# A change to a kernel

A Trainium2 kernel in raw Bass. Each change is traced through the code before it is run; then its result is given, and at the end why.

## The inputs

From the reference program:

~~~python
D_MODEL = 1024
BATCH = 1
SEQ = 512
DEPTH = 2
GRID_W = 64
CTX_LEN = 256
HEAD_DIM = 64
N_Q_HEADS = 8
N_KV_HEADS = 2
Q_GROUP = N_Q_HEADS // N_KV_HEADS
ATTN_W = N_Q_HEADS * HEAD_DIM
KV_W = N_KV_HEADS * HEAD_DIM
POOL_WINDOWS = (2, 4, 8, 16)
N_POOL_GROUPS = len(POOL_WINDOWS)
POOL_W = D_MODEL // 2
POOL_GROUP_W = POOL_W // N_POOL_GROUPS
CONV_W = D_MODEL // 2
CONV_K = 31
N_BRANCHES = 3
Q_END = ATTN_W
K_END = Q_END + KV_W
V_END = K_END + KV_W
P_END = V_END + POOL_W
C_END = P_END + 2 * CONV_W
IN_W = C_END + N_BRANCHES * D_MODEL
D_FF = -(-8 * D_MODEL // (3 * 256)) * 256
Q_BLOCK = 128
ROPE_THETA = 10000.0
EPS = 1e-6
kernel_name = 'hybrid_gqa_pool_conformer_prefix_dit'
_drawn_inputs = setup_inputs
def setup_inputs(seed: int = 0) -> dict:
    key = jax.random.key(seed)
    ks = jax.random.split(key, 32)
    f32 = jnp.float32
    D = D_MODEL
    def nrm(k, shape, scale):
        return jax.random.normal(k, shape, f32) * scale
    return {
        'x': nrm(ks[0], (BATCH, SEQ, D), 1.0),
        'c': nrm(ks[1], (BATCH, D), 1.0),
        'ctx': nrm(ks[2], (BATCH, CTX_LEN, D), 1.0),
        'c_ctx': nrm(ks[3], (D,), 1.0),
        'w_ada': nrm(ks[4], (DEPTH, D, 6 * D), 0.5 * D ** -0.5),
        'b_ada': nrm(ks[5], (DEPTH, 6 * D), 0.01),
        'g_pre1': 1.0 + nrm(ks[6], (DEPTH, D), 0.05),
        'g_post1': 1.0 + nrm(ks[7], (DEPTH, D), 0.05),
        'g_pre2': 1.0 + nrm(ks[8], (DEPTH, D), 0.05),
        'g_post2': 1.0 + nrm(ks[9], (DEPTH, D), 0.05),
        'w_in': nrm(ks[10], (DEPTH, D, IN_W), D ** -0.5),
        'q_norm': 1.0 + nrm(ks[11], (DEPTH, HEAD_DIM), 0.05),
        'k_norm': 1.0 + nrm(ks[12], (DEPTH, HEAD_DIM), 0.05),
        'w_attn_o': nrm(ks[13], (DEPTH, ATTN_W, D), ATTN_W ** -0.5),
        'pool_w': nrm(ks[14], (DEPTH, N_POOL_GROUPS, POOL_GROUP_W, POOL_GROUP_W), POOL_GROUP_W ** -0.5),
        'pool_scale': 1.0 + nrm(ks[15], (DEPTH, POOL_W), 0.05),
        'w_pool_o': nrm(ks[16], (DEPTH, POOL_W, D), POOL_W ** -0.5),
        'conv_dw': nrm(ks[17], (DEPTH, CONV_K, CONV_W), CONV_K ** -0.5),
        'conv_b': nrm(ks[18], (DEPTH, CONV_W), 0.01),
        'conv_ln_g': 1.0 + nrm(ks[19], (DEPTH, CONV_W), 0.05),
        'conv_ln_b': nrm(ks[20], (DEPTH, CONV_W), 0.01),
        'w_conv_o': nrm(ks[21], (DEPTH, CONV_W, D), CONV_W ** -0.5),
        'w_out': nrm(ks[22], (DEPTH, D, D), D ** -0.5),
        'w_ffn_in': nrm(ks[23], (DEPTH, D, 2 * D_FF), D ** -0.5),
        'w_ffn_out': nrm(ks[24], (DEPTH, D_FF, D), D_FF ** -0.5),
    }
def setup_inputs(seed=0):
    import zlib
    import numpy as np
    out = dict(_drawn_inputs(seed))
    spreads = {}
    factors = {'ctx': 4.27,
     'b_ada': 2.752,
     'g_post1': 2.727,
     'g_post2': 2.798,
     'q_norm': 8.0,
     'k_norm': 8.0,
     'pool_scale': 3.311,
     'conv_b': 8.0,
     'conv_ln_g': 4.166,
     'conv_ln_b': 28.013}
    for name, (base, spread) in spreads.items():
        noise = np.random.default_rng([zlib.crc32(name.encode()), seed]).standard_normal(out[name].shape)
        drawn = base * np.exp(spread * noise) if base else spread * noise
        out[name] = __import__('jax').numpy.asarray(drawn.astype(out[name].dtype))
    for name, factor in factors.items():
        out[name] = (out[name] * factor).astype(out[name].dtype)
    return out
~~~

## The kernel

This version passes the check below. Parts that the changes do not touch are left out, as marked.

~~~python
from contextlib import ExitStack
import numpy as np
import concourse.bass as bass
from concourse import mybir
F32 = mybir.dt.float32
F32R = mybir.dt.float32r
ACT = mybir.ActivationFunctionType
ALU = mybir.AluOpType
AX = mybir.AxisListType
P = 128
D = 1024
KT = D // P
CTX, LAT = 256, 512
T = CTX + LAT
LAYERS = 2
HD = 64
HEADS = 8
KV = 2
EPS = 1e-6
BR = 4
# ... lines 21 to 24 left out
FT = D_FF // P
GROUPS = (8, 8, 6)
# ... lines 27 to 33 stand in the diff
    FF_IN.append(_s)
# ... lines 35 to 50 stand in the diff
V_QN, V_KN, V_PS, V_DW = 80, 81, 82, 86
V_CB = V_DW + BR * TAPS
V_LG, V_LB = V_CB + BR, V_CB + 2 * BR
# ... lines 54 to 56 left out
TT = T // P
# ... lines 58 to 60 left out
GC, GL = HALF, HALF + CTX + HALF
GW = GL + LAT + HALF
CW = GW - 2 * HALF
# ... lines 64 to 73 stand in the diff
    return 8
def build(nc, io, known):
    noted = {}
    class Tally:
        def __init__(self, name):
            self.name, self.sem, self.n = name, ctx.enter_context(nc.semaphore(name)), 0
            tallies[name] = self
        def up(self, *name):
            self.n += 1
            if name:
                assert name not in noted, name
                noted[name] = (self.name, self.n)
            return self.sem, 1
        def ago(self, back=0):
            return self.sem, max(self.n - back, 1)
    tallies = {}
    def seen(*name):
        if name not in known:
            assert not known, name
            return tallies["rounded"].sem, 1
        tally, value = known[name]
        return tallies[tally].sem, value
    ctx = ExitStack()
    with ctx:
# ... lines 98 to 107 left out
        x, pt0h, pt0l, cg, cacc, ct, ml = overlay(
            "region_x", 4 * BR * (GW + CW) + 32,
            [("x", [KT, T], F32)],
            [("pt0h", [6, LAT], F32R), ("pt0l", [6, LAT], F32R)],
            [("conv_in", [BR, GW], F32), ("conv_acc", [BR, CW], F32)],
            [("conv_norm", [BR, T], F32)],
            [("merged_l", [KT, T], F32R)])
        pt1h, pt1l, acc, ada_first = overlay(
            "region_acc", 4 * KT * T,
            [("pt1h", [6, LAT], F32R), ("pt1l", [6, LAT], F32R)],
            [("acc", [KT, T], F32)],
            [("ada_first", [ADA_SLOTS, KT * P], F32)])
# ... lines 120 to 134 left out
        hh, hl, y_tmp = overlay(
            "region_h", 2 * half,
            [("h_h", [KT, T], F32R), ("h_l", [KT, T], F32R)],
            [("y_tmp", [6, T], F32)])
        gsq, xgy, gsq_sum, xgy_sum = y_tmp[:, 0:2], y_tmp[:, 2:4], y_tmp[:, 4], y_tmp[:, 5]
# ... lines 140 to 142 left out
        t1, t2, t3 = (sb(n, [800]) for n in ("t1", "t2", "t3"))
# ... lines 144 to 148 left out
        gain = sb("gain", [LAYERS, 4, KT, 2])
# ... lines 150 to 152 left out
        ps = ctx.enter_context(nc.psum_tensor("ps", [P, 8, 512], F32))
        psf = ps[:].rearrange("p b n -> p (b n)")
        A = [psf[:, 0:1024], psf[:, 1024:2048]]
        B = psf[:, 2048:3072]
        O = psf[:, 3072:3584]
        DD = psf[:, 3584:4096]
        OD, ODs = psf[:, 3072:4096], (O, DD)
# ... lines 160 to 172 left out
        x_loaded = [sem(f"x_loaded{k}") for k in range(KT)]
        rounded, split, used = Tally("rounded"), sem("split"), sem("used")
        ada_sum = Tally("ada_sum")
        ada_dot = Tally("ada_dot")
        pe_done = Tally("pe_done")
        act_tmp = Tally("act_tmp")
        act_hi = Tally("act_hi")
        act_out = Tally("act_out")
        dve_tmp = Tally("dve_tmp")
# ... lines 182 to 187 left out
        def chunks(lo):
            return ([(0, CTX, 1)] if lo == 0 else []) + [(CTX, T, 0)]
        def at(w, c0, c1):
            return w[:, 256 + c0:256 + c1]
# ... lines 192 to 227 left out
        def key_rows(ap, unit):
            h, q0, nk, q, nq, b = unit
# ... lines 230 to 236 stand in the diff
            return ns[:, (0, 1, 4, 5)[k % 4]]
        def norm_tile(n):
# ... lines 239 to 277 left out
        def _(pool):
# ... lines 279 to 289 left out
            def x_times(ly, st, lo, j):
                x_old = xm if st == "post1" else x
                if st == "post1":
                    pool.wait_ge(x_loaded[j], 16 * (ly + 2))
                pool.wait_ge(*seen("gy", ly, st, j))
                if j >= 2:
                    pool.wait_ge(*seen("vadd", ly, st, j - 2))
                out = xgy[:, j % 2, lo:T] if j else xgy_sum[:, lo:T]
                nc.gpsimd.tensor_tensor(out, x_old[:, j, lo:T], acc[:, j, lo:T], ALU.mult).then_inc(
                    *pool_norm.up("xgy", ly, st, j))
            def add_x(ly, st, lo, k):
                x_old = xm if st == "post1" else x
                if st == "post1":
                    pool.wait_ge(x_loaded[k], 16 * (ly + 2))
                pool.wait_ge(*seen("rt", ly, st, k))
                nc.gpsimd.tensor_tensor(x[:, k, lo:T], x_old[:, k, lo:T], acc[:, k, lo:T], ALU.add).then_inc(
                    *pool_norm.up("x", ly, st, k))
# ... lines 307 to 318 left out
            for ly in range(LAYERS):
                lo = lo_of(ly)
                for j in range(KT):
# ... lines 322 to 329 stand in the diff
                    for j in range(KT):
# ... lines 331 to 340 stand in the diff
                    split_run(at_s, LAYERS * SLABS)
                    for k in pool_last:
                        add_x(ly, "post2", lo, k)
        @block.tensor
        def _(pe):
            last_use = {}
            def take(w, *name):
# ... lines 348 to 354 stand in the diff
                    pe.wait_ge(split, s + 1)
# ... lines 356 to 361 stand in the diff
                                    at(out, c0, c1), w[:, s % RING, b * P:(b + 1) * P], m[:, kt, c0:c1],
                                    start=(kt == 0 and n == 0), stop=(kt == n_k - 1 and n == 2))
                        kt += 1
                    ins.then_inc(used, 1)
            def gemm_pair(outs, slabs, k_ready, cols):
                n_k, kt = sum(nb for _, _, nb in slabs), 0
# ... lines 368 to 392 left out
                    ins = nc.tensor.matmul(at(B if w == "B" else OD, c0, c1), mat, src(c0, c1), start=True, stop=True)
                ins.then_inc(*pe_done.up(*name))
            def token_sums(src, lo, kind, start=True, stop=True):
                for t in range(lo // P, TT):
                    first, last = t == lo // P, t == TT - 1
                    ins = nc.tensor.matmul(token_sum(kind, TOK[kind] + t, 1), src[:, t * P:(t + 1) * P], ones[:, 0:1],
                                           start=start and first, stop=stop and last)
                return ins
# ... lines 401 to 406 left out
            def spread(lo, kind, *name, heads=1, w="B"):
# ... lines 408 to 413 left out
                        ins = nc.tensor.matmul(at(B if w == "B" else OD, t * P, (t + 1) * P)[h * rows:(h + 1) * rows],
                                               token_rs[:, c:c + 1].to_broadcast([P, rows]), ident,
                                               start=True, stop=True)
                ins.then_inc(*pe_done.up("spread", *name))
            def square_sum(ly, st, lo, k):
                pe.wait_ge(*seen("sq2", ly, st, k))
                ins = token_sums(square(k), lo, st, start=(k == 0), stop=(k == KT - 2))
                ins.then_inc(*pe_done.up("sqsum", ly, st, k))
                noted[("stat", ly, st)] = noted[("sqsum", ly, st, k)]
# ... lines 423 to 437 stand in the diff
                shift_tile(k)
                shift_tile(k + 1)
                square_sum(0, "pre1", 0, k)
            pe.wait_ge(*seen("free", "ada", 0, 0))
            for ly in range(LAYERS):
                s0 = ly * SLABS
                lo = lo_of(ly)
                cols, full = chunks(lo), chunks(0)
# ... lines 446 to 534 left out
                for j in range(1, BR):
                    s = s0 + S_CONV + 2 * j
                    take(0, "cgate", ly, j)
                    gemm(A[0], [(s, 8)], hh, hl, cols)
# ... lines 539 to 561 stand in the diff
                    if j == 4:
                        pe.wait_ge(*seen("cqsum", ly))
# ... lines 564 to 576 stand in the diff
                    for f in range(f0, f0 + nf):
                        s = s0 + FF_IN[g] + 2 * (f - f0)
# ... lines 579 to 586 left out
                        gemm(A[1], [(s + 1, 8)], hh, hl, cols)
                    s = s0 + FF_OUT[g]
# ... lines 589 to 595 stand in the diff
        def _(act):
            nxt = [0]
# ... lines 598 to 608 left out
            def result_of(s):
                rounds(s + RING - 1)
                act.wait_ge(used, s + 1)
# ... lines 612 to 622 left out
            def h_high(ly, st, lo, shift, store=False):
                late, tile = lows_of(ly, st), norm_tile if (ly, st) == (0, "pre1") else scaled_tile
                for k in range(KT):
# ... lines 626 to 635 left out
                    if k in late:
                        act.wait_ge(*act_tmp.ago())
                        ins = nc.scalar.activation(hh[:, k, lo:T], t[:, lo:T], ACT.Copy)
                    ins.then_inc(*act_hi.up("hh", ly, st, k))
            def y_squares(ly, st, lo, j, src, scale):
                if j >= 2:
                    act.wait_ge(*seen("yadd", ly, st, j - 2))
                nc.scalar.activation((t1, t2)[j % 2][:, lo:T] if j else t3[:, lo:T], src, ACT.Square,
                                     scale=scale).then_inc(*act_tmp.up("ysq", ly, st, j))
# ... lines 645 to 651 stand in the diff
                ins.then_inc(*act_out.up("gsq", ly, st, j))
            def y_gained(ly, st, lo, j, src, which):
                if st == "post2":
# ... lines 655 to 660 stand in the diff
                ins.then_inc(*act_tmp.up("gy", ly, st, j))
            act.dma_start(cvec[:], io["c"]).then_inc(const_loaded, 16)
            act.dma_start(vec[:], io["vec"]).then_inc(const_loaded, 16)
            act.dma_start(const[:], io["const"]).then_inc(const_loaded, 16)
            for k in range(KT):
                act.dma_start(x[:, k, :], io["x"][:, k, :]).then_inc(x_loaded[k], 16)
            act.wait_ge(const_loaded, 16 * 3)
            nc.scalar.activation(silu_c[:], cvec[:], ACT.Tanh, scale=0.5).then_inc(*act_tmp.up("ctanh"))
# ... lines 669 to 672 left out
            for ly in range(LAYERS):
                s0 = ly * SLABS
# ... lines 675 to 769 left out
                def branch(b):
                    for j in range(KT):
                        s = s0 + (S_P0, S_P2)[b // 2] + 2 * j
                        result_of(s)
                        if j >= 2:
                            act.wait_ge(*seen("free", "value", ly, b, j - 2))
                        tt = (t1, t3)[j % 2]
                        nc.scalar.activation(tt[:, lo:T], at(A[0], lo, T), ACT.Tanh, scale=0.5).then_inc(
                            *act_out.up("free", "gate", ly, b, j))
                        rounds(s + RING)
                        if b == 2:
                            act.wait_ge(*seen("macc", ly, j))
                            nc.scalar.activation(mh[:, j, lo:T], acc[:, j, lo:T], ACT.Copy).then_inc(
# ... lines 783 to 790 stand in the diff
                            u0 = UC if s else UL
# ... lines 792 to 798 stand in the diff
                            u0 = UC if s else UL
                            ins = nc.scalar.activation(dh[:, c0:c1], d[:, u0:u0 + c1 - c0], ACT.Copy)
                        ins.then_inc(*act_hi.up("dh", ly, g))
                    else:
                        nc.scalar.activation(yph[:, g, lo:T], at(A[1], lo, T), ACT.Copy,
                                             scale=vec[:, ly, V_PS + g:V_PS + g + 1]).then_inc(
                            *act_hi.up("yph", ly, g))
                def ln_y():
                    act.wait_ge(*seen("taps", ly))
                    for j in range(BR):
                        for c0, c1, s in cols:
                            src = 0 if s or ly else GL - GC
# ... lines 811 to 821 left out
                def ln_act(j):
# ... lines 823 to 825 left out
                    nc.scalar.activation(ct[:, j, lo:T], ct[:, j, lo:T], ACT.Identity,
                                         scale=vec[:, ly, V_LG + j:V_LG + j + 1],
                                         bias=vec[:, ly, V_LB + j:V_LB + j + 1]).then_inc(*act_tmp.up())
                    act.wait_ge(*act_tmp.ago())
                    nc.scalar.activation(cacc[:, 2 + j % 2, lo:T], ct[:, j, lo:T], ACT.Tanh,
                                         scale=0.5).then_inc(*act_tmp.up("cth", ly, j))
                    act.wait_ge(*seen("cm", ly, j))
# ... lines 833 to 845 stand in the diff
                        ln_sq()
                    elif j == 3:
# ... lines 848 to 852 left out
                act.wait_ge(used, s0 + S_OUT)
                for k in range(KT):
                    act.dma_start(xm[:, k, lo:T], (io["x"] if ly == 0 else io["xs"])[:, k, lo:T]).then_inc(
                        x_loaded[k], 16)
                for j in range(KT):
                    result_of(s0 + S_OUT + j)
                    if j == 0:
# ... lines 860 to 868 stand in the diff
                f0 = 0
                for g, nf in enumerate(GROUPS):
# ... lines 871 to 882 left out
                    for j in range(KT):
                        result_of(s0 + FF_OUT[g] + j)
                        if g == 0:
                            nc.scalar.activation(acc[:, j, lo:T], at(A[j % 2], lo, T), ACT.Copy).then_inc(
                                *act_out.up("free", "ffo", ly, g, j))
                        elif g == 2:
                            act.wait_ge(*seen("free", "ffo", ly, g, j))
                            y_squares(ly, "post2", lo, j, acc[:, j, lo:T], 1.0)
                            if ly == 0:
                                y_gain_squares(ly, "post2", lo, j, acc[:, j, lo:T], 3)
                            y_gained(ly, "post2", lo, j, acc[:, j, lo:T], 3)
                rounds(s0 + SLABS + RING - 1)
                root("post2", TT, ly, "post2")
                if ly:
                    for k in range(KT):
                        act.wait_ge(*seen("x", ly, "post2", k))
# ... lines 899 to 901 left out
        def _(dve):
            v = nc.vector
            def link(ins, tally, *name):
                ins.then_inc(*tally.up(*name))
                dve.wait_ge(*tally.ago())
            def variance(kind, first, cols, n, *name):
                dve.wait_ge(*seen("stat", *name))
                c = TOK[kind] + first
                buf = token_rs[:, c:c + cols]
                link(v.tensor_scalar(buf, token_sum(kind, c, cols), 1.0 / n, EPS, ALU.mult, ALU.add), dve_tmp)
                link(v.reciprocal(buf, buf), dve_tmp, "var", *name)
# ... lines 913 to 934 left out
            def y_add(ly, st, lo, j):
                dve.wait_ge(*seen("ysq", ly, st, j))
                if j:
                    v.tensor_tensor(t3[:, lo:T], t3[:, lo:T], (t1, t2)[j % 2][:, lo:T], ALU.add).then_inc(
                        *dve_tmp.up("yadd", ly, st, j))
# ... lines 940 to 947 stand in the diff
                    noted[("vadd", ly, st, 0)] = noted[("xgy", ly, st, 0)]
# ... lines 949 to 963 stand in the diff
                    dve.wait_ge(*seen("gy", ly, st, KT - 1))
                v.tensor_tensor(acc[:, k, lo:T], acc[:, k, lo:T], at(B, lo, T), ALU.mult).then_inc(
# ... lines 966 to 978 stand in the diff
                dve.wait_ge(*seen("stat", *nxt))
                r = token_rs[:, TOK[st] + t0:TOK[st] + TT]
                old, new = x_sq[:, 0, t0:TT], x_sq[:, 1, t0:TT]
                link(v.tensor_tensor(new, token_sum("gsq", TOK["gsq"] + t0, n), r, ALU.mult), dve_tmp)
                link(v.scalar_tensor_tensor(out=new, in0=token_sum("xgy", TOK["xgy"] + t0, n), scalar=2.0, in1=new,
                                            op0=ALU.mult, op1=ALU.add), dve_tmp)
                link(v.tensor_tensor(new, new, r, ALU.mult), dve_tmp)
                link(v.tensor_tensor(old, old, new, ALU.add), dve_tmp)
# ... lines 987 to 1006 stand in the diff
                    for c0, c1, s in chunks(lo):
                        ins = v.scalar_tensor_tensor(
                            out=scaled_tile(k)[:, c0:c1], in0=x[:, k, c0:c1],
# ... lines 1010 to 1019 stand in the diff
            def last_residual(ly, st, lo):
                for k in range(KT):
                    post_scale(ly, st, lo, k)
                    if k not in pool_last:
                        dve.wait_ge(*dve_tmp.ago())
                        v.tensor_tensor(x[:, k, lo:T], x[:, k, lo:T], acc[:, k, lo:T], ALU.add).then_inc(
                            *dve_tmp.up("x", ly, st, k))
            def modulation(ly, g):
                m = mod[:, ly, 8 * g:8 * g + 8, :]
                b = vec[:, ly, V_BADA + 8 * g:V_BADA + 8 * g + 8]
                first = ly == 0 and g == 0
                if first:
                    dve.wait_ge(*seen("ada", 8 * g + 7))
                src = DD[:, 0:16].rearrange("p (t s) -> p t s", s=2) if first else m
# ... lines 1034 to 1056 left out
            def ada_step(*step):
                if step not in ADA_STEPS:
                    return
                for k in (ADA_STEPS[step][0], ADA_STEPS[step][0] + 1):
                    dve.wait_ge(ada_loaded[k % 2], 16 * ((k - ADA_START) // 2 + 1))
                    ada_dots(k, ada_raw[:, k % 2, :], OD)
                    if k % KT == KT - 1:
                        modulation(k // ADA, k % ADA // KT)
# ... lines 1065 to 1084 left out
            for ly in range(LAYERS):
# ... lines 1086 to 1177 left out
                for j in range(BR):
# ... lines 1179 to 1189 left out
                    dve.wait_ge(*dve_out.ago())
                    link(v.tensor_scalar(taps_of(ly, j), cg[:, j, a0:CW], vec[:, ly, V_DW + j * TAPS:V_DW + j * TAPS + 1],
                                         None, ALU.mult), dve_tap)
                    for t in range(1, FIRST):
# ... lines 1194 to 1200 stand in the diff
                                               op0=ALU.add, op1=ALU.mult).then_inc(*dve_out.up(*name))
                        return
# ... lines 1203 to 1210 left out
                for i in range(KT):
                    merge(0, i)
                    for t in range(3 - i % 2):
                        for j in range(BR):
                            dve.wait_ge(*dve_tap.ago(BR - 1))
                            shift = i // 2 * 5 + FIRST + 3 * (i % 2) + t
                            tap(j, shift, shift).then_inc(*dve_tap.up())
                dve.wait_ge(*dve_tap.ago())
                dve.wait_ge(*dve_out.ago())
                link(v.memset(t1[:, UC + CTX:UL], 0.0), dve_tmp, "taps", ly)
                if lo == 0:
# ... lines 1222 to 1228 stand in the diff
                                               scalar=vec[:, ly, V_PS + g:V_PS + g + 1], in1=yph[:, g, lo:T],
                                               op0=ALU.mult, op1=ALU.subtract).then_inc(
# ... lines 1231 to 1235 left out
                    src, e = t2, 1
                    for m in range(g):
# ... lines 1238 to 1242 left out
                        src = dst
# ... lines 1244 to 1292 left out
                for j in range(KT):
# ... lines 1294 to 1302 left out
                    elif j == 4:
                        ln_scale()
# ... lines 1305 to 1310 stand in the diff
                for j in range(KT):
# ... lines 1312 to 1318 stand in the diff
                    for f in range(f0, f0 + nf):
                        s = s0 + FF_IN[g] + 2 * (f - f0)
# ... lines 1321 to 1324 left out
                        dve.wait_ge(used, s + 2)
# ... lines 1326 to 1329 left out
                        v.tensor_tensor(midl[:, f - f0, lo:T], t3[:, lo:T], midh[:, f - f0, lo:T],
                                        ALU.subtract).then_inc(*dve_lo.up("midl", ly, f))
                        dve.wait_ge(*dve_lo.ago())
                        ada_step(ly, f"ffin{g}", f - f0)
                    f0 += nf
                    for j in range(KT):
                        if g:
                            dve.wait_ge(used, s0 + FF_OUT[g] + j + 1)
                            link(v.tensor_tensor(acc[:, j, lo:T], acc[:, j, lo:T], at(A[j % 2], lo, T), ALU.add),
                                 dve_out, "free", "ffo", ly, g, j)
                        if g < 2:
                            ada_step(ly, f"ffo{g}", j)
                        elif j:
                            y_add(ly, "post2", lo, j - 1)
# ... lines 1344 to 1352 stand in the diff
def program(nc, scratch, io):
    known = build(scratch[0], scratch[1], {})
    build(nc, io, known)
def slabs_of(l, w_in, w_attn_o, pool_w, w_pool_o, w_conv_o, w_out, w_ffn_in, w_ffn_out, out):
    q_end, v_end = HEADS * HD, HEADS * HD + 2 * KV * HD
    p_end = v_end + BR * P
    g_end = p_end + 2 * BR * P
    def put(s, w, cols, k0=0, k1=KT):
        n = k1 - k0
        out[s, :, 0:n * P] = w[k0 * P:k1 * P, cols:cols + P].reshape(n, P, P).transpose(1, 0, 2).reshape(P, n * P)
    for n, c in ((S_KV, q_end), (S_KV + 1, q_end + KV * HD)):
        put(n, w_in, c, 0, 4)
        put(n + 2, w_in, c, 4, 8)
    for j in range(BR):
# ... lines 1367 to 1381 stand in the diff
    for g, nf in enumerate(GROUPS):
        for f in range(nf):
# ... lines 1384 to 1456 left out
~~~

## The check

Each version is built for the chip and then run in the instruction-level simulator with its race detector on. The run must end, and the outputs must be finite and agree with the reference within bounds. A version can fail by a data race, a semaphore race, a deadlock, NaN or inf, wrong values, a read of memory that it has not written, or a refusal by the build. The simulator fills memory that was never written with NaN and refuses most reads of bytes that still belong to an earlier tile. The race detector takes semaphore waits and drains, with what follows from them, as order. Queue order serves between TensorE's matmuls and transposes, except in the row-tile case below; on another engine it does not order a compute instruction's write after an earlier compute instruction's read, whatever the distance. It also counts as data races, when nothing orders them, two engines on one PSUM bank and 32-partition quadrant, reads included; two matmuls from different row tiles of one tiling mode into one bank and quadrant; and two Pool instructions in which different Q7 cores both read or both write the same 16 partitions, the cores being counted from each operand's start partition. A wait on an engine's compute instruction covers its earlier compute instructions. Most reads of SBUF or PSUM bytes last written under another tensor's name are refused, padding included.

## Change 1, to the kernel above

~~~diff
--- before.py
+++ after.py
@@ -27,7 +27,7 @@
 RING = 4
 RAW = 2
 ADA = 48
-S_KV, S_Q, S_CONV, S_P0, S_POOL, S_P1, S_P2, S_OUT, S_FF = 0, 4, 8, 16, 32, 40, 56, 72, 80
+S_KV, S_Q, S_CONV, S_P0, S_POOL, S_P2, S_OUT, S_FF = 0, 4, 8, 16, 32, 56, 72, 80
 FF_IN, FF_OUT = [], []
 _s = S_FF
 for _n in GROUPS:
@@ -35,16 +35,19 @@
     FF_OUT.append(_s + 2 * _n)
     _s += 2 * _n + KT
 SLABS = _s
-POOL_ORDER = (("u", 3), ("u", 2), ("w", 3), ("u", 1), ("w", 2), ("u", 0), ("w", 1), ("w", 0))
+POOL_ORDER = (("u", 3), ("u", 2), ("w", 3), ("u", 1), ("w", 2), ("u", 0), ("w", 1), ("gate", 0), ("w", 0))
+POOL_ORDER += tuple(step for _j in range(KT - 1) for step in (("gate", _j + 1), ("value", _j))) + (("value", KT - 1),)
+S_STEP = {step: S_POOL + _n for _n, step in enumerate(POOL_ORDER)}
+POOL_BLOCKS = {"u": 8, "w": 1, "gate": 8, "value": 4}
 ADA_PE, ADA_START = KT, 2 * KT
 ADA_SLOTS = 6
 ADA_STEPS = {}
 for _phase, _slabs in (
-        ("p2", [S_P2 + 2 * _j for _j in range(KT)]), ("out", [S_OUT + _j for _j in range(4)]),
+        ("p1", {_j: S_STEP["gate", _j] for _j in (0, 3, 4, 7)}), ("p2", [S_P2 + 2 * _j for _j in range(KT)]),
         ("ffin0", [FF_IN[0] + 2 * _j for _j in range(GROUPS[0])]), ("ffo0", [FF_OUT[0] + _j for _j in range(6)]),
         ("ffin1", [FF_IN[1] + 2 * _j for _j in range(GROUPS[1])]),
         ("ffin2", [FF_IN[2] + 2 * _j for _j in range(GROUPS[2])])):
-    for _j, _slab in enumerate(_slabs):
+    for _j, _slab in (_slabs.items() if _phase == "p1" else enumerate(_slabs)):
         ADA_STEPS[(0, _phase, _j)] = (ADA_START + 2 * len(ADA_STEPS), _slab)
 assert ADA_START + 2 * len(ADA_STEPS) == LAYERS * ADA
 V_BADA, V_GPRE1, V_GPOST1, V_GPRE2, V_GPOST2 = 0, 48, 56, 64, 72
@@ -64,10 +67,10 @@
 UC, UL = 8, 8 + CTX + 8
 UW = UL + LAT + 8
 def slab_blocks(s):
-    if S_P0 <= s < S_POOL or S_P1 <= s < S_OUT:
+    if S_P0 <= s < S_POOL or S_P2 <= s < S_OUT:
         return 4 if s % 2 else 8
-    if S_POOL <= s < S_P1:
-        return 1 if POOL_ORDER[s - S_POOL][0] == "w" else 8
+    if S_POOL <= s < S_P2:
+        return POOL_BLOCKS[POOL_ORDER[s - S_POOL][0]]
     for g, n in enumerate(GROUPS):
         if FF_OUT[g] <= s < FF_OUT[g] + KT:
             return n
@@ -230,7 +233,7 @@
             n = q_tiles(unit) * P
             out = ap[:, 0:nk // P, q * n:(q + 1) * n]
             return out if n == P else out.rearrange("p k (r q) -> p k r q", q=P)
-        pool_lows, pool_lows_late, pool_last = (1, 3, 5), (5, 6, 7), (0, 2, 4, 6)
+        pool_lows, pool_lows_late, pool_last, pool_adds = (1, 3, 5), (5, 6, 7), (0, 2, 4, 6), (1, 2, 4, 5, 6)
         def lows_of(ly, st):
             return pool_lows if (ly, st) == (0, "pre1") else pool_lows_late
         def square(k):
@@ -322,8 +325,9 @@
                     stop = ly * SLABS + S_OUT + j + RING
                     split_run(at_s, stop)
                     at_s = stop
-                    x_times(ly, "post1", lo, j)
-                for k in range(0, KT, 2):
+                    if j < KT - 1:
+                        x_times(ly, "post1", lo, j)
+                for k in pool_adds:
                     add_x(ly, "post1", lo, k)
                 lows(ly, "pre2", lo)
                 if ly == 0:
@@ -331,10 +335,11 @@
                         stop = FF_OUT[2] + j + RING
                         split_run(at_s, stop)
                         at_s = stop
-                        x_times(ly, "post2", lo, j)
+                        if j < KT - 1:
+                            x_times(ly, "post2", lo, j)
                     split_run(at_s, SLABS + RING)
                     at_s = SLABS + RING
-                    for k in range(0, KT, 2):
+                    for k in pool_adds:
                         add_x(ly, "post2", lo, k)
                     lows(1, "pre1", 0)
                 else:
@@ -348,7 +353,7 @@
                 if w in last_use:
                     pe.wait_ge(*seen("free", *last_use[w]))
                 last_use[w] = name
-            def gemm(out, slabs, xh, xl, cols, k_ready=None):
+            def gemm(out, slabs, xh, xl, cols, k_ready=None, between=None):
                 kt = 0
                 n_k = sum(nb for _, nb in slabs)
                 for s, nb in slabs:
@@ -356,6 +361,8 @@
                     for b in range(nb):
                         if k_ready is not None:
                             pe.wait_ge(*k_ready(kt))
+                        if between is not None:
+                            between(kt)
                         for n, (w, m) in enumerate(((wh, xh), (wh, xl), (wl, xh))):
                             for c0, c1, _ in cols:
                                 ins = nc.tensor.matmul(
@@ -423,15 +430,27 @@
             def t_cols(t):
                 return lambda c0, c1: t[:, c0:c1]
             def renorm(ly, st, lo, nxt):
-                pe.wait_ge(*seen("ysum", ly, st))
-                token_sums(t3, lo, st).then_inc(*pe_done.up("stat", ly, st))
+                pe.wait_ge(*seen("ysq", ly, st, KT - 1))
+                token_sums(t2, lo, st, start=False).then_inc(*pe_done.up("stat", ly, st))
+                if nxt:
+                    pe.wait_ge(*seen("xgy", ly, st, KT - 1))
+                    token_sums(xgy[:, 1], lo, "xgy", start=False)
+                    pe.wait_ge(*seen("gsq", ly, st, KT - 1))
+                    token_sums(gsq[:, 1], lo, "gsq", start=False).then_inc(*pe_done.up("stat", *nxt))
                 spread(lo, st, ly, st)
                 if nxt:
-                    pe.wait_ge(*seen("usum", ly, st))
-                    token_sums(gsq_sum, lo, "gsq")
-                    pe.wait_ge(*seen("vsum", ly, st))
-                    token_sums(xgy_sum, lo, "xgy").then_inc(*pe_done.up("stat", *nxt))
                     spread(lo, nxt[1], *nxt, w="OD")
+            def early_sums(ly, st, lo, nxt, first):
+                def between(kt):
+                    if kt == first:
+                        pe.wait_ge(*seen("yadd", ly, st, KT - 2))
+                        token_sums(t3, lo, st, stop=False)
+                    elif kt == first + 1 and nxt:
+                        pe.wait_ge(*seen("uadd", ly, st, KT - 2))
+                        token_sums(gsq_sum, lo, "gsq", stop=False)
+                        pe.wait_ge(*seen("vadd", ly, st, KT - 2))
+                        token_sums(xgy_sum, lo, "xgy", start=False, stop=False)
+                return between
             pe.wait_ge(const_loaded, 16 * 3)
             pe.wait_ge(*seen("silu"))
             for k in range(0, KT, 2):
@@ -539,23 +558,28 @@
                     take(1, "cval", ly, j)
                     gemm(A[1], [(s + 1, 8)], hh, hl, cols)
                 def branch(b, xh, xl, j, ready=None):
-                    s = s0 + (S_P0, S_P1, S_P2)[b] + 2 * j
+                    s = s0 + (S_P0, None, S_P2)[b] + 2 * j
                     take(0, "gate", ly, b, j)
                     gemm(A[0], [(s, 8)], hh, hl, cols)
                     take(1, "value", ly, b, j)
                     gemm(A[1], [(s + 1, 4)], xh, xl, cols, None if j else ready)
+                def pool_gate(j):
+                    take(0, "gate", ly, 1, j)
+                    gemm(A[0], [(s0 + S_STEP["gate", j], 8)], hh, hl, cols)
+                def pool_product(g):
+                    take(1, "pout", ly, g)
+                    gemm(A[1], [(s0 + S_STEP["w", g], 1)], dh[:].rearrange("p (a t) -> p a t", a=1),
+                         dl[:].rearrange("p (a t) -> p a t", a=1), cols, k_ready=lambda k: seen("dl", ly, g))
                 for j in range(KT):
                     branch(0, oh, ol, j, lambda k: seen("ol", ly, k))
-                for n, (kind, g) in enumerate(POOL_ORDER):
-                    s = s0 + S_POOL + n
+                for kind, g in POOL_ORDER[:7]:
                     if kind == "u":
                         take(0, "pin", ly, g)
-                        gemm(A[0], [(s, 8)], hh, hl, cols)
+                        gemm(A[0], [(s0 + S_STEP["u", g], 8)], hh, hl, cols)
                     else:
-                        take(1, "pout", ly, g)
-                        gemm(A[1], [(s, 1)], dh[:].rearrange("p (a t) -> p a t", a=1),
-                             dl[:].rearrange("p (a t) -> p a t", a=1), cols,
-                             k_ready=lambda k: seen("dl", ly, g))
+                        pool_product(g)
+                pool_gate(0)
+                pool_product(0)
                 for j in range(KT):
                     if j == 2:
                         sums(ones, lambda c0, c1: cacc[:, 0, c0:c1], cols, ("cysum", ly), "cmu", ly)
@@ -564,13 +588,18 @@
                         token_sums(cacc[:, 0, :], lo, "conv").then_inc(*pe_done.up("stat", ly, "conv"))
                     if j == 5:
                         spread(lo, "conv", ly, "conv")
-                    branch(1, yph, ypl, j, lambda k: seen("ypl", ly, k))
+                    if j + 1 < KT:
+                        pool_gate(j + 1)
+                    take(1, "value", ly, 1, j)
+                    gemm(A[1], [(s0 + S_STEP["value", j], 4)], yph, ypl, cols,
+                         None if j else lambda k: seen("ypl", ly, k))
                 for j in range(KT):
                     branch(2, ych, ycl, j, lambda k: seen("ycl", ly, k))
                 for j in range(KT):
                     take(j % 2, "out", ly, j)
                     gemm(A[j % 2], [(s0 + S_OUT + j, 8)], mh, ml, cols,
-                         k_ready=(lambda k: seen("ml", ly, k)) if j == 0 else None)
+                         k_ready=(lambda k: seen("ml", ly, k)) if j == 0 else None,
+                         between=early_sums(ly, "post1", lo, True, 6) if j == KT - 1 else None)
                 renorm(ly, "post1", lo, (ly, "pre2"))
                 f0 = 0
                 for g, nf in enumerate(GROUPS):
@@ -589,7 +618,8 @@
                     for j in range(KT):
                         take(j % 2, "ffo", ly, g, j)
                         gemm(A[j % 2], [(s + j, nf)], midh, midl, cols,
-                             k_ready=(lambda k: seen("midl", ly, f0 + k)) if j == 0 else None)
+                             k_ready=(lambda k: seen("midl", ly, f0 + k)) if j == 0 else None,
+                             between=early_sums(ly, "post2", lo, ly == 0, 4) if g == 2 and j == KT - 1 else None)
                     f0 += nf
                 renorm(ly, "post2", lo, (1, "pre1") if ly == 0 else None)
         @block.scalar
@@ -645,7 +675,7 @@
             def y_gain_squares(ly, st, lo, j, src, which):
                 if j >= 2:
                     act.wait_ge(*seen("uadd", ly, st, j - 2))
-                out = gsq[:, j % 2] if j else gsq_sum
+                out = gsq[:, j % 2] if j else at(B, 0, T)
                 for c0, c1, s in chunks(lo):
                     ins = nc.scalar.activation(out[:, c0:c1], src[:, c0 - lo:c1 - lo], ACT.Square,
                                                scale=gain[:, ly, which, j, s:s + 1])
@@ -655,6 +685,8 @@
                     act.wait_ge(*seen("ysq", ly, st, j))
                     if ly == 0:
                         act.wait_ge(*seen("gsq", ly, st, j))
+                        if j == KT - 1:
+                            act.wait_ge(*seen("xgy", ly, st, j))
                 for c0, c1, s in chunks(lo):
                     ins = nc.scalar.activation(acc[:, j, c0:c1], src[:, c0 - lo:c1 - lo], ACT.Copy,
                                                scale=gain[:, ly, which, j, s:s + 1])
@@ -783,8 +815,19 @@
                                 *act_hi.up("mh", ly, j))
                 act.wait_ge(*seen("free", "cval", ly, BR - 1))
                 branch(0)
-                for n, (kind, g) in enumerate(POOL_ORDER):
-                    result_of(s0 + S_POOL + n)
+                def pool_tanh(j):
+                    result_of(s0 + S_STEP["gate", j])
+                    if j < 2:
+                        act.wait_ge(*seen("dl", ly, 0))
+                    else:
+                        act.wait_ge(*seen("free", "value", ly, 1, j - 2))
+                    nc.scalar.activation((t1, t3)[j % 2][:, lo:T], at(A[0], lo, T), ACT.Tanh, scale=0.5).then_inc(
+                        *act_out.up("free", "gate", ly, 1, j))
+                for kind, g in POOL_ORDER[:9]:
+                    if kind == "gate":
+                        pool_tanh(0)
+                        continue
+                    result_of(s0 + S_STEP[kind, g])
                     if kind == "u":
                         act.wait_ge(*(seen("dev", ly, g + 1) if g < BR - 1 else seen("pads", ly)))
                         for c0, c1, s in cols:
@@ -792,7 +835,7 @@
                             ins = nc.scalar.activation(t1[:, u0:u0 + c1 - c0], at(A[0], c0, c1), ACT.Copy)
                         ins.then_inc(*act_out.up("free", "pin", ly, g))
                         if g < BR - 1:
-                            act.wait_ge(used, s0 + S_POOL + POOL_ORDER.index(("w", g + 1)) + 1)
+                            act.wait_ge(used, s0 + S_STEP["w", g + 1] + 1)
                         act.wait_ge(*seen("dev", ly, g))
                         d = (t3, t2)[g % 2]
                         for c0, c1, s in cols:
@@ -833,13 +876,9 @@
                     nc.scalar.activation(ych[:, j, lo:T], ct[:, j, lo:T], ACT.Copy, scale=0.5).then_inc(
                         *act_hi.up("ych", ly, j))
                 for j in range(KT):
-                    result_of(s0 + S_P1 + 2 * j)
-                    if j >= 2:
-                        act.wait_ge(*seen("free", "value", ly, 1, j - 2))
-                    tt = (t1, t3)[j % 2]
-                    nc.scalar.activation(tt[:, lo:T], at(A[0], lo, T), ACT.Tanh, scale=0.5).then_inc(
-                        *act_out.up("free", "gate", ly, 1, j))
-                    result_of(s0 + S_P1 + 2 * j + 1)
+                    if j + 1 < KT:
+                        pool_tanh(j + 1)
+                    result_of(s0 + S_STEP["value", j])
                     if j == 0:
                         ln_y()
                     elif j == 2:
@@ -860,9 +899,13 @@
                         act.wait_ge(*seen("ml", ly, KT - 1))
                     y = at(A[j % 2], lo, T)
                     y_squares(ly, "post1", lo, j, y, 0.5)
-                    y_gained(ly, "post1", lo, j, y, 1)
+                    if j < KT - 1:
+                        y_gained(ly, "post1", lo, j, y, 1)
                     y_gain_squares(ly, "post1", lo, j, y, 1)
                     noted[("free", "out", ly, j)] = noted[("gsq", ly, "post1", j)]
+                    if j == KT - 1:
+                        y_gained(ly, "post1", lo, j, y, 1)
+                        noted[("free", "out", ly, j)] = noted[("gy", ly, "post1", j)]
                 root("post1", TT, ly, "post1")
                 root("pre2", TT, ly, "pre2")
                 h_high(ly, "pre2", lo, 3 * KT)
@@ -940,8 +983,6 @@
                     dve.wait_ge(*dve_tmp.ago())
                 else:
                     noted[("yadd", ly, st, 0)] = noted[("ysq", ly, st, 0)]
-                if j == KT - 1:
-                    noted[("ysum", ly, st)] = noted[("yadd", ly, st, j)]
             def gain_adds(ly, st, lo, j):
                 if j == 0:
                     noted[("uadd", ly, st, 0)] = noted[("gsq", ly, st, 0)]
@@ -949,15 +990,22 @@
                     return
                 dve.wait_ge(*seen("gsq", ly, st, j))
                 dve.wait_ge(*seen("gsq", ly, st, 0))
-                link(v.tensor_tensor(gsq_sum[:, lo:T], gsq_sum[:, lo:T], gsq[:, j % 2, lo:T], ALU.add), dve_tmp,
-                     "uadd", ly, st, j)
+                out = gsq_sum[:, lo:T] if j == KT - 2 else at(B, lo, T)
+                link(v.tensor_tensor(out, at(B, lo, T), gsq[:, j % 2, lo:T], ALU.add), dve_tmp, "uadd", ly, st, j)
                 dve.wait_ge(*seen("xgy", ly, st, j))
                 dve.wait_ge(*seen("xgy", ly, st, 0))
-                link(v.tensor_tensor(xgy_sum[:, lo:T], xgy_sum[:, lo:T], xgy[:, j % 2, lo:T], ALU.add), dve_tmp,
-                     "vadd", ly, st, j)
-                if j == KT - 1:
-                    noted[("usum", ly, st)] = noted[("uadd", ly, st, j)]
-                    noted[("vsum", ly, st)] = noted[("vadd", ly, st, j)]
+                old = xgy_sum[:, lo:T] if j == 1 else at(OD, lo, T)
+                out = xgy_sum[:, lo:T] if j == KT - 2 else at(OD, lo, T)
+                link(v.tensor_tensor(out, old, xgy[:, j % 2, lo:T], ALU.add), dve_tmp, "vadd", ly, st, j)
+            def last_product(ly, st, lo, src, which):
+                x_old = xm if st == "post1" else x
+                if st == "post1":
+                    dve.wait_ge(x_loaded[KT - 1], 16 * (ly + 2))
+                for c0, c1, s in chunks(lo):
+                    ins = v.scalar_tensor_tensor(out=xgy[:, 1, c0:c1], in0=src[:, c0 - lo:c1 - lo],
+                                                 scalar=gain[:, ly, which, KT - 1, s:s + 1],
+                                                 in1=x_old[:, KT - 1, c0:c1], op0=ALU.mult, op1=ALU.mult)
+                    ins.then_inc(*(dve_tmp.up() if s else dve_tmp.up("xgy", ly, st, KT - 1)))
             def post_scale(ly, st, lo, k):
                 if k == 0:
                     dve.wait_ge(*seen("spread", ly, st))
@@ -966,13 +1014,6 @@
                     *dve_tmp.up("rt", ly, st, k))
                 if k == KT - 1:
                     noted[("free", "spread", ly, st)] = noted[("rt", ly, st, k)]
-            def add_x(ly, st, lo, k):
-                dve.wait_ge(*seen("rt", ly, st, k))
-                if st == "post1":
-                    dve.wait_ge(x_loaded[k], 16 * (ly + 2))
-                x_old = xm if st == "post1" else x
-                v.tensor_tensor(x[:, k, lo:T], x_old[:, k, lo:T], acc[:, k, lo:T], ALU.add).then_inc(
-                    *dve_tmp.up("x", ly, st, k))
             def next_variance(ly, st, lo, nxt):
                 t0 = lo // P
                 n = TT - t0
@@ -987,20 +1028,15 @@
                 buf = token_rs[:, TOK[nxt[1]] + t0:TOK[nxt[1]] + TT]
                 link(v.tensor_scalar(buf, old, 1.0 / D, EPS, ALU.mult, ALU.add), dve_tmp)
                 link(v.reciprocal(buf, buf), dve_tmp, "var", *nxt)
+            def add_x(ly, st, lo, k):
+                x_old = xm if st == "post1" else x
+                if st == "post1":
+                    dve.wait_ge(x_loaded[k], 16 * (ly + 2))
+                dve.wait_ge(*dve_tmp.ago())
+                v.tensor_tensor(x[:, k, lo:T], x_old[:, k, lo:T], acc[:, k, lo:T], ALU.add).then_inc(
+                    *dve_tmp.up("x", ly, st, k))
             def renorm(ly, st, lo, nxt, which, shift):
-                y_add(ly, st, lo, KT - 1)
-                variance(st, lo // P, (T - lo) // P, D, ly, st)
-                gain_adds(ly, st, lo, KT - 1)
-                for k in range(3):
-                    post_scale(ly, st, lo, k)
-                add_x(ly, st, lo, 1)
-                dve.wait_ge(*seen("rs", ly, st))
-                next_variance(ly, st, lo, nxt)
-                for k in range(3, 5):
-                    post_scale(ly, st, lo, k)
-                add_x(ly, st, lo, 3)
-                dve.wait_ge(*seen("spread", *nxt))
-                for k in range(KT):
+                def scaled(k):
                     dve.wait_ge(*seen("x", ly, st, k))
                     if k == KT - 1:
                         dve.wait_ge(*seen("hl", *nxt, 0))
@@ -1010,10 +1046,20 @@
                             scalar=gain[:, nxt[0], which, k, s:s + 1], in1=at(OD, c0, c1),
                             op0=ALU.mult, op1=ALU.mult)
                         ins.then_inc(*(dve_tmp.up("t", *nxt, k) if s == 0 else dve_tmp.up()))
-                    if k + 5 < KT:
-                        post_scale(ly, st, lo, k + 5)
-                        if k != 1:
-                            add_x(ly, st, lo, k + 5)
+                variance(st, lo // P, (T - lo) // P, D, ly, st)
+                dve.wait_ge(*seen("rs", ly, st))
+                next_variance(ly, st, lo, nxt)
+                post_scale(ly, st, lo, 0)
+                add_x(ly, st, lo, 0)
+                for k in (1, 2):
+                    post_scale(ly, st, lo, k)
+                dve.wait_ge(*seen("spread", *nxt))
+                for k in range(KT):
+                    scaled(k)
+                    if k + 3 < KT:
+                        post_scale(ly, st, lo, k + 3)
+                        if k + 3 not in pool_adds:
+                            add_x(ly, st, lo, k + 3)
                     if k and k - 1 not in pool_lows_late:
                         low(*nxt, lo, shift, scaled_tile, k - 1)
                 noted[("free", "spread", *nxt)] = noted[("t", *nxt, KT - 1)]
@@ -1194,7 +1240,7 @@
                         link(tap(j, t, t), dve_tap)
                 def merge(b, j):
                     dve.wait_ge(*seen("free", "gate", ly, b, j))
-                    dve.wait_ge(used, s0 + (S_P0, S_P1, S_P2)[b] + 2 * j + 2)
+                    dve.wait_ge(used, s0 + (S_STEP["value", j] + 1 if b == 1 else (S_P0, None, S_P2)[b] + 2 * j + 2))
                     tt, dst, name = (t1, t3)[j % 2], acc[:, j, lo:T], ("free", "value", ly, b, j)
                     if b == 0:
                         v.scalar_tensor_tensor(out=dst, in0=tt[:, lo:T], scalar=1.0, in1=at(A[1], lo, T),
@@ -1222,7 +1268,9 @@
                     v.memset(t1[:, 0:UC], 0.0).then_inc(*dve_tmp.up())
                 link(v.memset(t1[:, UL + LAT:UW], 0.0), dve_tmp, "pads", ly)
                 b0 = 0 if lo == 0 else UL - 8
-                for n, (kind, g) in enumerate(POOL_ORDER):
+                for kind, g in POOL_ORDER[:9]:
+                    if kind == "gate":
+                        continue
                     if kind == "w":
                         dve.wait_ge(*seen("yph", ly, g))
                         v.scalar_tensor_tensor(out=ypl[:, g, lo:T], in0=at(A[1], lo, T),
@@ -1305,6 +1353,7 @@
                     elif j < 7:
                         ln_silu(2 * (j - 5))
                         ln_silu(2 * (j - 5) + 1)
+                    ada_step(ly, "p1", j)
                 for j in range(KT):
                     merge(2, j)
                     ada_step(ly, "p2", j)
@@ -1312,7 +1361,8 @@
                     if j:
                         y_add(ly, "post1", lo, j - 1)
                         gain_adds(ly, "post1", lo, j - 1)
-                    ada_step(ly, "out", j)
+                dve.wait_ge(used, s0 + S_OUT + KT)
+                last_product(ly, "post1", lo, at(A[1], lo, T), 1)
                 renorm(ly, "post1", lo, (ly, "pre2"), 2, 3 * KT)
                 f0 = 0
                 for g, nf in enumerate(GROUPS):
@@ -1344,9 +1394,9 @@
                             if ly == 0:
                                 gain_adds(ly, "post2", lo, j - 1)
                 if ly == 0:
+                    last_product(ly, "post2", lo, acc[:, KT - 1, lo:T], 3)
                     renorm(ly, "post2", lo, (1, "pre1"), 0, 0)
                 else:
-                    y_add(ly, "post2", lo, KT - 1)
                     variance("post2", lo // P, (T - lo) // P, D, ly, "post2")
                     last_residual(ly, "post2", lo)
     return noted
@@ -1367,15 +1417,16 @@
         put(S_Q + j, w_in, j * P)
         put(S_CONV + 2 * j, w_in, p_end + (BR + j) * P)
         put(S_CONV + 2 * j + 1, w_in, p_end + j * P)
-    for n, (kind, g) in enumerate(POOL_ORDER):
-        if kind == "u":
-            put(S_POOL + n, w_in, v_end + g * P)
-        else:
-            out[S_POOL + n, :, 0:P] = pool_w[g]
-    for b, (s, w) in enumerate(((S_P0, w_attn_o), (S_P1, w_pool_o), (S_P2, w_conv_o))):
-        for j in range(KT):
-            put(s + 2 * j, w_in, g_end + b * D + j * P)
-            put(s + 2 * j + 1, w, j * P, 0, BR)
+    for g in range(BR):
+        put(S_STEP["u", g], w_in, v_end + g * P)
+        out[S_STEP["w", g], :, 0:P] = pool_w[g]
+    for j in range(KT):
+        put(S_P0 + 2 * j, w_in, g_end + j * P)
+        put(S_P0 + 2 * j + 1, w_attn_o, j * P, 0, BR)
+        put(S_STEP["gate", j], w_in, g_end + D + j * P)
+        put(S_STEP["value", j], w_pool_o, j * P, 0, BR)
+        put(S_P2 + 2 * j, w_in, g_end + 2 * D + j * P)
+        put(S_P2 + 2 * j + 1, w_conv_o, j * P, 0, BR)
     for j in range(KT):
         put(S_OUT + j, w_out, j * P)
     f0 = 0
~~~

### Trace

1. Hunks in order.
- Slab constants: S_P1 goes. POOL_ORDER grows to 24 steps with S_STEP and POOL_BLOCKS. ADA steps move from "out" (4) to "p1" (j = 0, 3, 4, 7).
- slab_blocks: block counts follow POOL_BLOCKS.
- pool_adds = (1, 2, 4, 5, 6).
- Pool: x_times only for j < 7; add_x over pool_adds.
- gemm: gains a `between(kt)` callback.
- PE renorm: split into early sums (t3, gsq_sum, xgy_sum) and late ones (t2, gsq[:,1], xgy[:,1]).
- PE branches: the pool gate is issued one step ahead of its value. The last "out" and last "ffo" gemms take early_sums.
- ACT: gsq 0 goes to PSUM at(B); the last gy is moved or given a wait; pool_tanh.
- DVE: y_add(7) goes. Running sums sit in at(B) and at(OD). last_product is new; renorm is reordered.
- DVE loops and slab packing follow.

2. Slab numbering. The pool range is S_POOL = 32 to S_P2 = 56, 24 slabs. POOL_ORDER has 9 + 14 + 1 = 24 entries, so every slab is named. "u" and "gate" take 8 blocks, "w" 1, "value" 4, and `put(..., 0, BR)` packs 4 for values. The sequence is gate 0, w 0, gate 1, value 0, ..., gate 7, value 6, value 7. PE issues pool_gate(0), pool_product(0), then per j gate j+1 and value j. ACT's result_of calls follow the same sequence. Counts agree.

3. ADA count. Removed 4, added 4; the assert's total is unchanged. The slab given for p1 is S_STEP["gate", j], increasing. Does the move keep OD free? ada_dots uses OD, and "out" no longer calls it while OD holds the xgy sum, so that conflict is avoided.

4. Tanh tiles. t1 and t3 alternate. For j < 2 pool_tanh waits "dl" of group 0, the last pooling use of t1 and t3; afterwards it waits value j-2. tanh(j+1) comes before the wait for value j, and needs merge(j-1), whose operands were issued earlier. No cycle appears here.

5. Operands of the new PSUM work. `v.tensor_tensor(out, at(B, lo, T), gsq[...])` has one PSUM input, and at(OD) with xgy in SBUF likewise; both are legal. At j = 1 vadd reads xgy_sum from SBUF and writes OD; at j = 6 it returns to xgy_sum. uadd begins from at(B), written by ACT for j = 0. Pool's j = 0 product still lands in SBUF, as GpSimd needs. last_product reads A[1] as its only PSUM tensor. First reads therefore have writers.

6. Early sums in post1, layer 0. At kt = 6 of gemm j = 7, PE waits yadd 6. DVE's out loop holds only `if j: y_add(j-1); gain_adds(j-1)` with no wait on `used`, so at j = 7 it runs y_add(6) once ACT has made ysq 6, from the j = 6 product. Is gemm 7 needed for that? No; PE gets yadd 6, then uadd 6 and vadd 6, whose inputs come from j = 6 as well. It can proceed.

7. Bank safety there. PE waits only yadd 6 before writing the "post1" token sums. After that increment DVE's gain_adds(6) may still read B (banks 4, 5) and OD (6, 7), and ACT's gy 6 and gsq 6 may still read A[0] (0, 1). The token sums sit on 128 partitions. The Trainium skill's PSUM page makes two engines on one bank and quadrant a collision even at different columns. The body of token_sum is left out, so the bank is not printed. Banks 2 and 3 hold the open gemm, where the `start=True` of the sums would clear its written-bits. A conflict looks probable, but its place cannot be quoted.

8. Early sums in post2, layer 0. FF_OUT[2] gemms have nf = 6, so kt runs 0 to 5, and early_sums is passed first = 4 with j = 7. At kt = 4 PE executes `pe.wait_ge(*seen("yadd", ly, st, KT - 2))`, yadd 6. Where does DVE make yadd 6? In the g = 2 loop: `dve.wait_ge(used, s0 + FF_OUT[g] + j + 1)`, the acc addition, then `elif j: y_add(ly, "post2", lo, j - 1)`.

9. Trips by hand. j = 0: DVE waits used = FF_OUT[2] + 1, no y_add. j = 1: waits +2, then y_add(0). j = 6: waits +7, met by gemm 6, then y_add(5). j = 7: waits +8, then would run y_add(6). The +8 increment is `ins.then_inc(used, 1)` after all six blocks of gemm 7. PE stands before block 4 of that gemm, waiting for y_add(6).

10. Could another line supply either side? `used` rises once per slab, at the end of gemm, and PE is an in-order stream, so no later slab can lift it to +8. y_add(6) has one call in this stage, after the wait in DVE's in-order stream; the removed y_add(KT-1) was for j = 7. dve_tmp increments come from DVE instructions, which are stopped at the same wait. The lines between the wait and y_add are all printed. In the earlier code PE took its sums only after gemm 7, so the cycle is new. The same early sum is also passed in layer 1.

11. The rest, briefly. DVE renorm order: post_scale(0..2), then scaled k with post_scale k+3; adds 0, 3, 7 on DVE and 1, 2, 4, 5, 6 on Pool cover all eight. In post2 ACT's last gy waits xgy 7 before overwriting acc, since last_product reads acc raw. Those close.

12. Weighing. The cycle of steps 8 to 10 follows from printed lines and holds on every schedule: PE waits yadd 6, DVE waits the end of the gemm that PE is inside. The bank conflict of step 7 would come earlier in the run, but rests on an unprinted bank. The forecast is that the run stops in the last feed-forward output gemm of layer 0 with PE and DVE waiting on each other; a reported PSUM race is the alternative.

Verdict before the run: it deadlocks (chance of passing: 3 in 100).

### Result

The version failed with a data race.

~~~text
PsumBankConflict: PSUM bank conflict (core 0): DVE READ(ps) and the earlier PE WRITE(ps) both use PSUM bank 4, partitions 0-31, and nothing orders them: the earlier instruction is PE instruction #3875 and engine DVE is only synchronized with PE instructions through #3838.
Prior Instruction I-5875 :  PE Matmult wait:S[dve_tmp]>=303 out=[dt.float32@ps_set+2048:[[4096, 128], [1, 1]]] in=[dt.float32@const_set+128:[[2112, 128], [1, 1]], dt.float32@t3_set:[[800, 128], [1, 128]]] start_tensor_calc=True stop_tensor_calc=False tile_size=(128, 128) tile_position=(0, 0) 
Current Instruction I-17614 : DVE TensorTensor wait:S[act_out]>=111 out=[dt.float32@y_tmp_set+3072:[[4608, 128], [1, 768]]] in=[dt.float32@ps_set+2304:[[4096, 128], [1, 768]], dt.float32@y_tmp_set:[[4608, 128], [1, 768]]] op=AluOpType.add  update:S[dve_tmp]++1
~~~

## Why change 1 failed

Another version passed the same check. Against the failing version (the hunks that bear on the fault; 6 others are left out):

~~~diff
--- before.py
+++ after.py
@@ -443,12 +443,11 @@
             def early_sums(ly, st, lo, nxt, first):
                 def between(kt):
                     if kt == first:
-                        pe.wait_ge(*seen("yadd", ly, st, KT - 2))
+                        pe.wait_ge(*seen("uadd" if nxt else "yadd", ly, st, KT - 2))
                         token_sums(t3, lo, st, stop=False)
                     elif kt == first + 1 and nxt:
-                        pe.wait_ge(*seen("uadd", ly, st, KT - 2))
+                        pe.wait_ge(*seen("vadd", ly, st, KT - 2))
                         token_sums(gsq_sum, lo, "gsq", stop=False)
-                        pe.wait_ge(*seen("vadd", ly, st, KT - 2))
                         token_sums(xgy_sum, lo, "xgy", start=False, stop=False)
                 return between
             pe.wait_ge(const_loaded, 16 * 3)
@@ -1383,18 +1369,18 @@
                         ada_step(ly, f"ffin{g}", f - f0)
                     f0 += nf
                     for j in range(KT):
+                        if g == 2 and j:
+                            y_add(ly, "post2", lo, j - 1)
+                            if ly == 0:
+                                gain_adds(ly, "post2", lo, j - 1)
                         if g:
                             dve.wait_ge(used, s0 + FF_OUT[g] + j + 1)
                             link(v.tensor_tensor(acc[:, j, lo:T], acc[:, j, lo:T], at(A[j % 2], lo, T), ALU.add),
                                  dve_out, "free", "ffo", ly, g, j)
                         if g < 2:
                             ada_step(ly, f"ffo{g}", j)
-                        elif j:
-                            y_add(ly, "post2", lo, j - 1)
-                            if ly == 0:
-                                gain_adds(ly, "post2", lo, j - 1)
                 if ly == 0:
-                    last_product(ly, "post2", lo, acc[:, KT - 1, lo:T], 3)
+                    last_product(ly, "post2", lo)
                     renorm(ly, "post2", lo, (1, "pre1"), 0, 0)
                 else:
                     variance("post2", lo // P, (T - lo) // P, D, ly, "post2")
~~~

The pair is in `early_sums`. PE waits only for `seen("yadd", ly, st, KT - 2)` (`dve_tmp>=303`), then `token_sums(t3, lo, st, stop=False)` writes element 2048 of `ps`, the start of bank 4. DVE's `y_add(6)` makes that increment. Next on DVE is `gain_adds(6)`, whose uadd reads `at(B, lo, T)`: 2048 + 256 = 2304, for 768 elements, so banks 4 and 5. The message fits that instruction: input `y_tmp` + 0 is `gsq[:, 0]` (6 % 2), output `y_tmp` + 3072 = 4 × 768 is `gsq_sum`. With 768 columns, layer 0's post1 is likely. Nothing makes PE wait for that read.

The deciding rule is the skill's PSUM one, applied by the message: two engines may not be unordered on one bank and quadrant, even at disjoint columns.

The old kernel kept `gsq_sum` in SBUF until the sums. The repair waits for `"uadd" if nxt else "yadd"`. uadd 6 is the last use of B, and the wait covers earlier DVE work, so this is a cure. On a chip an overlap would raise `PSUM_COLLISION` and give DVE wrong data, so a chip is exposed to harm too.

The trace in hindsight. Step 7 held the cause: PE waits only yadd 6 while DVE "may still read B". It set this aside because `token_sum` is not printed, and step 12 ranked the later deadlock first. Printed lines nearly settled it by elimination. Banks 4 and 5 meet uadd 6, 6 and 7 meet vadd 6 on OD, and 0 and 1 meet ACT's gy 6 and gsq 6 on `A[0]`, all unordered. Only banks 2 and 3 give no race, and there `start=True` hits the open gemm. Step 6's "It can proceed" tested progress only. Step 5 likewise tested only whether the operands are legal and have writers: in post1 `last_product` reads `A[1]` after waits on `used` and `x_loaded`, while ACT's ysq 7, gsq 7 and gy 7 read the same banks 2 and 3, and no printed line orders the two engines.

The deadlock of steps 8 to 10 stands by the code, but was not run: PE waits yadd 6 inside gemm 7 while DVE waits `used` for that gemm before `y_add(6)`. It comes after post1. The passing version lacks it, since `y_add(ly, "post2", lo, j - 1)` now precedes the `used` wait.

To carry over. When a running sum moves into PSUM and matmuls move earlier, check that the matmul's wait covers the last read of that bank, not only the producer of its SBUF operand. If the bank is not printed, try each candidate bank before ranking a later fault first.
